# A change to a kernel

A Trainium2 kernel in raw Bass. Each change is traced through the code before it is run; then its result is given, and at the end why.

## The inputs

From the reference program:

~~~python
D_MODEL = 1024
BATCH = 1
SEQ = 512
DEPTH = 1
DEC_BATCH = 8
DEC_SEQ = 1
PAST_LEN = 1024
PAGE_SIZE = 128
N_GROUPS = 3
GROUP_WINDOWS = (128, 512, 2048)
GROUP_DILATIONS = (1, 4, 16)
HEADS_PER_GROUP = 8
HEAD_DIM = 64
ATTN_WIDTH = HEADS_PER_GROUP * HEAD_DIM
QKV_WIDTH = N_GROUPS * ATTN_WIDTH
CONV_CH = D_MODEL
CONV_WIDTH = 31
D_FF = 4 * D_MODEL
BLOCK = 128
IN_WIDTH = 3 * QKV_WIDTH + 2 * CONV_CH + 2 * D_MODEL
EPS = 1e-6
ATTN_SCALE = 1.0 / math.sqrt(HEAD_DIM)
kernel_name = "dilated_swa_conformer_conv_gated_hybrid_step"
_drawn_inputs = setup_inputs
def setup_inputs(seed: int = 0) -> dict:
    key = jax.random.key(seed)
    ks = jax.random.split(key, 24)
    f32 = jnp.float32
    nrm = lambda k, shape, scale: jax.random.normal(k, shape, f32) * scale
    inp = {}
    inp['x_prompt'] = nrm(ks[0], (BATCH, SEQ, D_MODEL), 1.0)
    inp['x_sample'] = nrm(ks[1], (DEC_BATCH, DEC_SEQ, D_MODEL), 1.0)
    for g in range(N_GROUPS):
        lb = min(GROUP_WINDOWS[g], PAST_LEN)
        shape = (DEPTH, DEC_BATCH, lb, HEADS_PER_GROUP, HEAD_DIM)
        inp['cache_k%d' % (g + 1)] = nrm(ks[2 + 2 * g], shape, 1.0)
        inp['cache_v%d' % (g + 1)] = nrm(ks[3 + 2 * g], shape, 1.0)
    inp['state_conv'] = nrm(ks[8], (DEPTH, DEC_BATCH, CONV_WIDTH - 1, CONV_CH), 0.5)
    inp['norm1_g'] = 1.0 + nrm(ks[9], (DEPTH, D_MODEL), 0.05)
    inp['w_in'] = nrm(ks[10], (DEPTH, D_MODEL, IN_WIDTH), D_MODEL ** -0.5)
    inp['q_norm_g'] = 1.0 + nrm(ks[11], (DEPTH, N_GROUPS, HEAD_DIM), 0.05)
    inp['k_norm_g'] = 1.0 + nrm(ks[12], (DEPTH, N_GROUPS, HEAD_DIM), 0.05)
    inp['conv_w'] = nrm(ks[13], (DEPTH, CONV_WIDTH, CONV_CH), CONV_WIDTH ** -0.5)
    inp['conv_b'] = nrm(ks[14], (DEPTH, CONV_CH), 0.01)
    inp['conv_ln_g'] = 1.0 + nrm(ks[15], (DEPTH, CONV_CH), 0.05)
    inp['conv_ln_b'] = nrm(ks[16], (DEPTH, CONV_CH), 0.01)
    inp['w_attn_out'] = nrm(ks[17], (DEPTH, ATTN_WIDTH, D_MODEL), ATTN_WIDTH ** -0.5)
    inp['w_conv_out'] = nrm(ks[18], (DEPTH, CONV_CH, D_MODEL), CONV_CH ** -0.5)
    inp['w_o'] = nrm(ks[19], (DEPTH, D_MODEL, D_MODEL), D_MODEL ** -0.5)
    inp['norm2_g'] = 1.0 + nrm(ks[20], (DEPTH, D_MODEL), 0.05)
    inp['w_ff1'] = nrm(ks[21], (DEPTH, D_MODEL, D_FF), D_MODEL ** -0.5)
    inp['w_ff2'] = nrm(ks[22], (DEPTH, D_FF, D_MODEL), D_FF ** -0.5)
    return inp
def setup_inputs(seed=0):
    import zlib
    import numpy as np
    out = dict(_drawn_inputs(seed))
    spreads = {}
    factors = {'q_norm_g': 8.0, 'conv_b': 8.0, 'conv_ln_g': 2.84, 'conv_ln_b': 8.0}
    for name, (base, spread) in spreads.items():
        noise = np.random.default_rng([zlib.crc32(name.encode()), seed]).standard_normal(out[name].shape)
        drawn = base * np.exp(spread * noise) if base else spread * noise
        out[name] = __import__('jax').numpy.asarray(drawn.astype(out[name].dtype))
    for name, factor in factors.items():
        out[name] = (out[name] * factor).astype(out[name].dtype)
    return out
~~~

## The kernel

This version passes the check below. Parts that the changes do not touch are left out, as marked.

~~~python
from contextlib import ExitStack
import concourse.bass as bass
from concourse import mybir
F32 = mybir.dt.float32
F32R = mybir.dt.float32r
I32 = mybir.dt.int32
ALU = mybir.AluOpType
ACT = mybir.ActivationFunctionType
AX = mybir.AxisListType
P = 128
D = 1024
KT = D // P
TP = 512
NB = TP // P
TS = 8
T = TP + TS
HT = T // 2
G = 3
# ... lines 19 to 21 left out
CW = 31
DFF = 4096
EPS = 1e-6
NEG = -1e30
LOWEST = -3e38
DIL = (1, 4, 16)
# ... lines 28 to 32 left out
COL_GB = COL_GA + D
COL_GATE_A = COL_GB + D
COL_GATE_C = COL_GATE_A + D
U_GLU = 0
U_QKV = U_GLU + 16
PER_T = 9 + 2
U_CGATE = U_QKV + 4 * PER_T
U_COUT = U_CGATE + 8
U_AOUT = U_COUT + 8
U_WO = U_AOUT + 4
U_FF = U_WO + 8
# ... lines 44 to 49 stand in the diff
    cuts, at = [], 0
    for slot in range(17):
        n = 2 if slot == 0 else 3
        cuts.append(taps[at:at + n])
        at += n
    assert at >= len(taps)
    return cuts
def build_step(nc, x_prompt, x_sample, cache_k1, cache_v1, cache_k2, cache_v2, cache_k3, cache_v3,
               state_conv, norm1_g, w_in, q_norm_g, k_norm_g, conv_w, conv_b, conv_ln_g, conv_ln_b,
               w_attn_out, w_conv_out, w_o, norm2_g, w_ff1, w_ff2,
               y_prompt, y_sample, pk1, pv1, pk2, pv2, pk3, pv3, p_conv,
# ... lines 61 to 67 left out
    with ctx:
        def sem(name):
            return ctx.enter_context(nc.semaphore(name))
        BASE = 16512
        def place(name, shape, dt, at):
            size = 4
            for n in shape[1:]:
                size *= n
            at = (at + 31) // 32 * 32
            return nc.alloc_sbuf_tensor_at(name, shape, dt, offset=BASE + at), at + size
        pos = 0
        x_high, pos = place("x_high", [P, KT, T], F32R, pos)
        x_low, pos = place("x_low", [P, KT, T], F32R, pos)
        w_raw0, pos = place("w_raw0", [P, KT, P], F32, pos)
        w_raw1, pos = place("w_raw1", [P, KT, P], F32, pos)
        w_high0, pos = place("w_high0", [P, KT, P], F32R, pos)
        w_high1, pos = place("w_high1", [P, KT, P], F32R, pos)
        w_low0, pos = place("w_low0", [P, KT, P], F32R, pos)
        w_low1, pos = place("w_low1", [P, KT, P], F32R, pos)
        w_raw, w_high, w_low = (w_raw0, w_raw1), (w_high0, w_high1), (w_low0, w_low1)
        ident, pos = place("ident", [P, P], F32, pos)
        ones, pos = place("ones", [P, P], F32, pos)
        head_ones, pos = place("head_ones", [P, P], F32, pos)
        mask, pos = place("mask", [P, G, TP], F32, pos)
        dist, pos = place("dist", [P, P], I32, pos)
        dist_mod, pos = place("dist_mod", [P, P], I32, pos)
        mod_mask, pos = place("mod_mask", [P, P], F32, pos)
        qk_gain, pos = place("qk_gain", [P, 6], F32, pos)
        NCV = CW + 4
        chan, pos = place("chan", [P, KT, NCV], F32, pos)
        C_BIAS, C_LNG, C_LNB, C_N2 = CW, CW + 1, CW + 2, CW + 3
        eps_col, pos = place("eps_col", [P, 1], F32, pos)
        credit, pos = place("credit", [P, 8], F32, pos)
        s_small, pos = place("s_small", [P, 16], F32, pos)
# ... lines 102 to 107 stand in the diff
        UW = CW - 1 + T
        U0 = pos
        u_in, pos = place("u_in", [P, KT, UW], F32, pos)
        conv, pos = place("conv", [P, KT, T], F32, pos)
        attn, pos = place("attn", [P, 4, T], F32, pos)
        QR = pos
        at = QR
        x_tok, at = place("x_tok", [P, 5, D], F32, at)
        gain1, at = place("gain1", [P, D], F32, at)
        junk, at = place("junk", [P, D], F32, at)
        xn_tok, at = place("xn_tok", [P, 2, D], F32, at)
        chan_rows, at = place("chan_rows", [NCV, D], F32, at)
        state_rows, at = place("state_rows", [120, 2, D], F32, at)
# ... lines 121 to 125 left out
        k_tok, at = place("k_tok", [P, NB, G, P], F32, at)
# ... lines 127 to 132 left out
        gate_stage = glu_sig
        GEND = at
        state, at = place("state", [P, KT, TS, CW - 1], F32, at)
        assert at <= 212863 - 64, at
        c_high, _ = place("c_high", [P, KT, T], F32R, U0)
        at = QR
        c_low, at = place("c_low", [P, KT, T], F32R, at)
        KB = at
        kbuf, at = place("kbuf", [P, TS, AW], F32, at)
        qbuf, at = place("qbuf", [P, TS, AW], F32, at)
        _, at2 = place("x_tok2_", [P, 5, D], F32, KB)
# ... lines 144 to 165 left out
        o_high = nc.alloc_sbuf_tensor_at("o_high", [P, 4, T], F32R, offset=BASE + U0 + 4 * KT * UW)
        o_low = nc.alloc_sbuf_tensor_at("o_low", [P, 4, T], F32R, offset=BASE + U0 + 4 * KT * UW + 16 * T)
# ... lines 168 to 176 left out
        assert at <= GA - 4 * KT * T, (at, GA)
        y_feat, at = place("y_feat", [P, 2, T], F32, GA + 4 * T * 8)
        y_tok, at = place("y_tok", [P, 2, NB, P], F32, at)
        ys_tok, at = place("ys_tok", [TS, 2, P], F32, at)
        assert at <= 212863 - 64, at
        ps = ctx.enter_context(nc.psum_tensor("ps", [P, 8, 512], F32))
        def pair(n):
            return ps[:, 2 * n:2 * n + 2, 0:HT]
        def halves(a):
            return a.rearrange("p (h c) -> p h c", h=2)
        gate_rows = nc.dram_tensor("gate_rows", [P, KT, T], F32).ap()
        scratch = nc.dram_tensor("new_qkv", [3, TS, G, AW], F32).ap()
        raw_full = [sem("raw_full0"), sem("raw_full1")]
        cast_done = sem("cast_done")
# ... lines 191 to 197 stand in the diff
        qkg_in = sem("qkg_in")
        consts = sem("consts")
        pool_c = sem("pool_c")
        dve_c = sem("dve_c")
        mask_done = sem("mask_done")
        x_sq = sem("x_sq")
        x_var = sem("x_var")
        x_sd = sem("x_sd")
        x_rs = sem("x_rs")
# ... lines 207 to 213 left out
        state_done = sem("state_done")
# ... lines 215 to 217 left out
        sconv = sem("sconv")
        sq_done = sem("sq_done")
        tb_full = sem("tb_full")
        tb_free = sem("tb_free")
# ... lines 222 to 234 left out
        rows_free = sem("rows_free")
# ... lines 236 to 249 left out
        gate_copied = sem("gate_copied")
# ... lines 251 to 275 left out
        s_out = sem("s_out")
# ... lines 277 to 287 left out
        hid_done = sem("hid_done")
        hid_hi = sem("hid_hi")
        hid_lo = sem("hid_lo")
# ... lines 291 to 296 stand in the diff
        new_rows = sem("new_rows")
        win = w_in[0].rearrange("(k p) n -> p k n", p=P)
        wao = w_attn_out[0].rearrange("(k p) n -> p k n", p=P)
        wco = w_conv_out[0].rearrange("(k p) n -> p k n", p=P)
        wo = w_o[0].rearrange("(k p) n -> p k n", p=P)
        wf1 = w_ff1[0].rearrange("(k p) n -> p k n", p=P)
        wf2 = w_ff2[0].rearrange("(q k p) n -> q p k n", q=4, p=P)
# ... lines 304 to 311 stand in the diff
                sp.dma_start(w_raw[a % 2][:, :, :] if dst is None else dst, src).then_inc(raw_full[a % 2], 16)
            def copy_rows(g, which, b):
                src = rows((cache_k, cache_v)[which][g])
# ... lines 315 to 317 left out
                sp.dma_start(dst[bass.ds(b, 1), 0:n, :], src[bass.ds(b, 1), skip:skip + n, :]).then_inc(copies, 16)
            for u in range(2):
                load(u, 0, 0, win[:, :, COL_GA + u * D:COL_GA + u * D + P])
            sp.dma_start(chan_rows[0:CW, :], conv_w[0]).then_inc(chan_in, 16)
            for r, vec in ((C_BIAS, conv_b), (C_LNG, conv_ln_g), (C_LNB, conv_ln_b), (C_N2, norm2_g)):
                sp.dma_start(chan_rows[r:r + 1, :], vec).then_inc(chan_in, 16)
            sp.dma_start(state_rows[:, :, :], state_conv[0].rearrange("(h b) r c -> (b r) h c", h=2)).then_inc(state_in, 16)
# ... lines 325 to 345 left out
            with sp.Fori(0, 2) as it:
                for j in range(4):
                    load(U_COUT + j, 4, it, wco[:, :, bass.ds(it * 4 * P + j * P, P)])
            with sp.Fori(0, 2) as it:
                for j in range(2):
                    load(U_AOUT + j, 2, it, wao[:, :, bass.ds(it * 4 * P + j * 2 * P, 2 * P)],
                         w_raw[j][:, :, :].rearrange("p k n -> p (k n)").rearrange("p (k n) -> p k n", k=4))
            with sp.Fori(0, 2) as it:
                for j in range(4):
                    load(U_WO + j, 4, it, wo[:, :, bass.ds(it * 4 * P + j * P, P)])
            for c in range(2):
                with sp.Fori(0, 4) as it:
                    for j in range(4):
                        load(U_FF + 32 * c + j, 4, it, wf1[:, :, bass.ds(it * 4 * P + 16 * c * P + j * P, P)])
                    copy_rows(2, 0, it + 4 * c)
                with sp.Fori(0, 4) as it:
# ... lines 362 to 367 stand in the diff
            sp.wait_ge(kv_stored, 16 * 6 * 4)
# ... lines 369 to 375 stand in the diff
            tb = [0]
            def bank():
                n = tb[0]
                tb[0] += 1
                pe.wait_ge(tb_free, cnt(TB_PER_T, n + 1))
                return 6 + n % 2
            def project(i):
                if i < 2:
                    pe.wait_ge(o_norm, cnt(8, 2))
                elif i == 2:
                    pe.wait_ge(gate_copied, cnt(2, 2))
# ... lines 387 to 399 stand in the diff
                    mm = pe.matmul(ps[:, bank(), 0:HT], head_ones[:, :], square[:, i % 2, h * HT:(h + 1) * HT], start=True, stop=True)
                mm.then_inc(tb_full, 2)
            def kv_transposes(src):
                nb = bank()
                for blk in range(NB):
                    mm = pe.transpose(ps[:, nb, blk * P:(blk + 1) * P], src[:, blk * P:(blk + 1) * P], ident[:, :])
                mm.then_inc(tb_full, 1)
            def new_transposes(srcs):
                nb = bank()
                for g in range(G):
                    mm = pe.transpose(ps[0:TS, nb, g * P:(g + 1) * P], srcs[:, g, TP:T], ident[:, :])
                mm.then_inc(tb_full, 1)
            def score(j):
                hh, b = j // 4, j % 4
                hp = slice(hh * E, (hh + 1) * E)
                if j:
                    pe.wait_ge(exp_done, cnt(8, j))
# ... lines 417 to 425 left out
            def attend(j):
# ... lines 427 to 429 left out
                pe.wait_ge(exp_done, cnt(8, j + 1))
# ... lines 431 to 434 left out
                        mm = pe.transpose(ps[:, nb, n * P:(n + 1) * P], probs[:, j % 2, c0:c0 + P], ident[:, :])
                    mm.then_inc(tb_full, 1)
# ... lines 437 to 443 stand in the diff
                    if gi + 2 < len(groups):
                        turn(gi + 2)
                    for n, (g, kb) in enumerate(groups[gi]):
                        c0 = (4 * gi + n) * P
# ... lines 448 to 457 stand in the diff
                project(i)
                if 1 <= i <= 6:
                    sums(i - 1)
            for i in (3, 4):
                if i == 3:
                    pe.wait_ge(norm_done, cnt(6, 5))
                kv_transposes(qk[:, i, :])
            project(8)
            pe.wait_ge(norm_done, cnt(6, 6))
            kv_transposes(qk[:, 5, :])
            pe.wait_ge(v_done, cnt(3, 2))
# ... lines 469 to 471 left out
            new_transposes(qk[:, 0:G, :])
            pe.wait_ge(v_done, cnt(3, 3))
# ... lines 474 to 479 stand in the diff
                    score(j + 1)
                attend(j)
            pe.wait_ge(o_norm, cnt(8, 8 + 2))
            nb = bank()
# ... lines 484 to 490 stand in the diff
                if not part:
                    pe.wait_ge(split_done, at_(a + 1 + 2, b, it))
                wh, wl = w_high[a % 2], w_low[a % 2]
                nk = KT
                if cols is not None:
                    nk = 4
                    wh = wh[:, :, :].rearrange("p k n -> p (k n)").rearrange("p (k n) -> p k n", k=4)
                    wl = wl[:, :, :].rearrange("p k n -> p (k n)").rearrange("p (k n) -> p k n", k=4)
                for k in (range(nk) if part is None else (part,)):
                    if ready is not None:
                        ready(k)
                    n0 = 0 if cols is None else cols
                    for n, (w, x) in enumerate(((wh, high), (wh, low), (wl, high))):
                        for h in range(2):
                            mm = pe.matmul(out[:, h, :], w[:, k, n0:n0 + P], x[:, k0 + k, h * HT:(h + 1) * HT],
                                           start=(first and k == 0 and n == 0), stop=(last and k == nk - 1 and n == 2))
                return mm
# ... lines 508 to 541 left out
            def tile(n, b, it):
                pe.wait_ge(tile_free, at_(n + 1, b, it))
                return pair(n % 2)
# ... lines 545 to 564 left out
            for j in range(8):
                unit(U_COUT + j, 0, 0, tile(8 + j, 0, 0), c_high, c_low,
                     ready=(lambda k: pe.wait_ge(c_low_done, k + 1)) if j == 0 else None).then_inc(unit_done, 1)
# ... lines 568 to 585 left out
            pe.wait_ge(ln_rs, 1)
            for ct in range(4):
                for b in range(TS):
# ... lines 589 to 602 stand in the diff
                for b in range(NB):
                    mm = pe.transpose(ps[:, 4 + k % 3, b * P:(b + 1) * P], x_tok2[:, b, k * P:(k + 1) * P], ident[:, :])
                mm.then_inc(xt_full, 1)
            for k in range(KT):
                mm = pe.transpose(ps[:, 7, k * TS:(k + 1) * TS], x_tok2[0:TS, NB, k * P:(k + 1) * P], ident[0:TS, 0:TS])
            mm.then_inc(xt_full, 1)
            with pe.Fori(0, 2) as it:
                for j in range(4):
                    unit(U_WO + j, 4, it, tile(24 + j, 4, it), c_high, c_low,
                         ready=(lambda k: pe.wait_ge(m_low, k + 1)) if j == 0 else None).then_inc(unit_done, 1)
            for c in range(2):
                base = U_FF + 32 * c
                tiles = 32 + 24 * c
                if c == 0:
                    for j in range(4):
                        unit(base + j, 0, 0, tile(tiles + j, 0, 0), x_high, x_low,
                             ready=(lambda k: pe.wait_ge(hn_low, k + 1)) if j == 0 else None).then_inc(unit_done, 1)
# ... lines 620 to 662 left out
        def ln_silu(act, k):
            act.wait_ge(ln_scaled, k + 1)
            act.activation(conv[:, k, :], conv[:, k, :], ACT.Silu, scale=chan[:, k, C_LNG:C_LNG + 1],
                           bias=chan[:, k, C_LNB:C_LNB + 1]).then_inc(silu_done, 1)
            act.wait_ge(silu_done, k + 1)
            act.activation(c_high[:, k, :], conv[:, k, :], ACT.Copy).then_inc(c_high_done, 1)
        def act_pair(act, cast, done, tt, t2):
            def cnt(per_t, n):
                return at_(per_t * t2 + n, 2 * per_t, tt)
            def next_cast(i):
                cast(U_QKV + PER_T * t2 + i + 2, 2 * PER_T, tt)
            tb = [0]
            def copy_bank(dst, np_, ncols, view=None):
                n = tb[0]
                tb[0] += 1
                act.wait_ge(tb_full, cnt(TB_PER_T, n + 1))
                src = ps[0:np_, 6 + n % 2, 0:ncols]
                if view:
                    src = src.rearrange("p (b c) -> p b c", c=P)
                return act.activation(dst, src, ACT.Copy)
            def root(i):
                tb[0] += 2
                act.wait_ge(tb_full, cnt(TB_PER_T, tb[0]))
                act.activation(halves(rstd[:, i % 2, :]), ps[:, 6:8, 0:HT], ACT.Ln, scale=1.0 / E, bias=eps_col[:, :]).then_inc(tb_free, 2)
# ... lines 687 to 692 stand in the diff
                    act.activation(halves(square[:, i % 2, :]), pair(i % 3), ACT.Square).then_inc(sq_done, 1)
                else:
                    act.activation(halves(v_feat[:, i - 6, :]), pair(i % 3), ACT.Copy).then_inc(v_done, 1)
                if 1 <= i <= 6:
# ... lines 697 to 705 stand in the diff
            copy_bank(new_tok[:, 0, :, :], TS, G * P, True).then_inc(tb_free, 1)
            copy_bank(v_tok[:, :, 2, :], P, 512, True).then_inc(tb_free, 1)
            copy_bank(new_tok[:, 1, :, :], TS, G * P, True).then_inc(tb_free, 1)
            copy_bank(new_tok[:, 2, :, :], TS, G * P, True).then_inc(tb_free, 1)
            def exponent(j):
                b = j % 4
                act.wait_ge(max_done, cnt(8, j + 1))
# ... lines 713 to 720 left out
            for j in range(8):
                b = j % 4
                n = (min(b, 1) + 1) + 2 * (b + 1)
                for c0 in range(0, n, 4):
                    m = min(4, n - c0)
# ... lines 726 to 734 stand in the diff
        def _(act):
            def cast(a, b, it):
                act.wait_ge(raw_full[a % 2], at_(16 * (a // 2 + 1), 8 * b, it))
                act.wait_ge(unit_done, at_(a + 1, b, it))
# ... lines 739 to 754 stand in the diff
            act.activation(chan[:, :, :], ps[:, 3, 0:KT * NCV], ACT.Copy).then_inc(chan_done, 1)
            for i in range(5):
                n = P if i < NB else TS
                act.wait_ge(x_tr, i + 1)
                act.activation(x_high[:, :, i * P:i * P + n],
                               ps[:, 2 * (i % 2):2 * (i % 2) + 2, :].rearrange("p h (k c) -> p (h k) c", k=4)[:, :, 0:n],
                               ACT.Copy).then_inc(x_high_done, 1)
            act.wait_ge(state_tr, 1)
            act.activation(state[:, :, :, :].rearrange("p (h k) b r -> p h (k b r)", h=4), ps[:, 4:8, 0:480], ACT.Copy).then_inc(state_done, 1)
            with act.Fori(0, 4) as it:
                for j in range(4):
                    cast(U_GLU + j + 2, 4, it)
                    if j % 2:
                        done(U_GLU + j, 4, it)
                        act.wait_ge(u_done, at_(j // 2 + 1, 2, it))
                        act.activation(halves(glu_sig[:, j // 2, :]), pair(j), ACT.Sigmoid).then_inc(glu_sig_done, 1)
# ... lines 771 to 867 left out
        def x_part(dve, i):
            n = P if i < NB else TS
            dve.wait_ge(x_high_done, i + 1)
            dve.tensor_tensor(x_low[:, :, i * P:i * P + n],
                              ps[:, 2 * (i % 2):2 * (i % 2) + 2, :].rearrange("p h (k c) -> p (h k) c", k=4)[:, :, 0:n],
                              x_high[:, :, i * P:i * P + n].bitcast(F32), ALU.subtract).then_inc(x_low_done, 1)
# ... lines 874 to 896 left out
        def dve_pair(dve, split, tt, t2):
            def cnt(per_t, n):
                return at_(per_t * t2 + n, 2 * per_t, tt)
# ... lines 900 to 902 left out
            def taps(slot):
                for tile, k in cuts[slot]:
                    n = tt * 4 + 2 * t2 + tile
                    before = at_(8 * GLU_TAPS + per_t * t2 + made[0] - 1, 2 * per_t, tt)
                    tap(dve, n, k, before)
                    made[0] += 1
            def norm(i):
                dve.wait_ge(rs_done, cnt(6, i + 1))
                dve.scalar_tensor_tensor(halves(qk[:, i, :]), pair(i % 3), qk_gain[:, i:i + 1], halves(rstd[:, i % 2, :]),
                                         ALU.mult, ALU.mult).then_inc(norm_done, 1)
            for i in range(9):
# ... lines 914 to 920 stand in the diff
                dve.memset(job_sum[:, j % 2, 0:3], 0.0)
                for g in range(G):
                    n = (min(b, 1) + 1 if g == 0 else b + 1) * P
                    dve.tensor_tensor_reduce(ps[:, g, 512 - n:512], ps[:, g, 512 - n:512], mask[:, g, 512 - n:512], 1.0,
                                             LOWEST, ALU.add, ALU.max, job_max[:, j % 2, g:g + 1]).then_inc(masked, 1)
                dve.wait_ge(masked, cnt(24, 3 * j + 3))
                dve.tensor_reduce(job_max[:, j % 2, 3:4], job_max[:, j % 2, 0:3], AX.X, ALU.max, negate=True).then_inc(max_done, 1)
            def finish(j):
                dve.wait_ge(exp_done, cnt(8, j + 1))
                dve.tensor_reduce(job_sum[:, j % 2, 3:4], job_sum[:, j % 2, 0:3], AX.X, ALU.add).then_inc(sum_done, 1)
                dve.wait_ge(sum_done, cnt(8, j + 1))
                dve.reciprocal(job_sum[:, j % 2, 3:4], job_sum[:, j % 2, 3:4]).then_inc(rsum_done, 1)
                dve.wait_ge(rsum_done, cnt(8, j + 1))
                dve.wait_ge(o_done, cnt(8, j + 1))
# ... lines 935 to 947 stand in the diff
                dve.wait_ge(cast_done, at_(a + 1, b, it))
                dve.tensor_tensor(w_low[a % 2][:, :, :], w_raw[a % 2][:, :, :], w_high[a % 2][:, :, :].bitcast(F32),
                                  ALU.subtract).then_inc(split_done, 1)
            def done(a, b, it):
                dve.wait_ge(unit_done, at_(a + 1 + 2, b, it))
            for i, (s, n) in enumerate(((split_done, 2), (unit_done, 2), (tile_free, 2), (tb_free, 2),
                                        (o_norm, 2), (u_done, 2), (y_copied, 2), (rows_free, 1))):
                dve.memset(credit[:, i:i + 1], 0.0).then_inc(s, n)
            dve.memset(s_small[:, 3:4], 0.0).then_inc(gate_copied, 2)
# ... lines 957 to 974 stand in the diff
                    split(1, 0, 0)
                if i >= 1:
                    x_part(dve, i - 1)
            x_part(dve, 4)
            dve.wait_ge(qkg_in, 16 * 12)
# ... lines 980 to 985 stand in the diff
            with dve.Fori(0, 4) as it:
                for j in range(4):
                    split(U_GLU + j + 2, 4, it)
                    n = it * 2 + j // 2
                    if j % 2:
                        dve.wait_ge(glu_sig_done, at_(j // 2 + 1, 2, it))
                        dve.tensor_tensor(halves(u_in[:, bass.ds(n, 1), CW - 1:UW].rearrange("p o c -> p (o c)")), pair(j - 1),
                                          halves(glu_sig[:, j // 2, :]), ALU.mult).then_inc(u_done, 1)
                        dve.wait_ge(u_done, at_(j // 2 + 1 + 2, 2, it))
                        glu_taps(n, j // 2, 0, it)
                        if j == 3:
# ... lines 997 to 1025 stand in the diff
            for j in range(8):
                split(U_CGATE + j + 2, 0, 0)
                if j in (0, 1):
                    dve.wait_ge(mean_done, 1)
                    for k in range(4 * j, 4 * (j + 1)):
                        dve.tensor_tensor(halves(conv[:, k, :]), halves(conv[:, k, :]), ps[:, 4:6, 0:HT], ALU.subtract).then_inc(centred, 1)
                if j in (1, 2):
                    for k in range(4 * (j - 1), 4 * j):
# ... lines 1034 to 1036 left out
                        else:
                            dve.wait_ge(csq_sum, k)
                            dve.tensor_tensor(ln_sum[:, :], ln_sum[:, :], ln_sq[:, k % 4, :], ALU.add).then_inc(csq_sum, 1)
                if j == 3:
                    dve.wait_ge(ln_rs, 1)
                if j in (3, 4):
                    for k in range(4 * (j - 3), 4 * (j - 2)):
                        dve.tensor_tensor(conv[:, k, :], conv[:, k, :], ln_rstd[:, :], ALU.mult).then_inc(ln_scaled, 1)
# ... lines 1045 to 1049 left out
            for j in range(8):
                if j == 0:
                    dve.wait_ge(tile_free, 8 + 2)
                split(U_COUT + j + 2, 0, 0)
                done(U_COUT + j, 0, 0)
                gc = halves(gate_c[:, j, :])
                dve.tensor_tensor(gc, pair(j % 2), gc, ALU.mult).then_inc(tile_free, 1)
                if j == 2:
                    dve.wait_ge(s_ptc, 2)
                    dve.wait_ge(v_in[1], 16)
                    for h in range(2):
                        qh = by_head(qbuf, P, 4 * h, 4 * h + 4)
                        dve.tensor_tensor(qh, qh, prob_of(1, P, 4 * h, 4 * h + 4), ALU.mult).then_inc(v_sum, 1)
                if j in (4, 5):
                    h = j - 4
                    dve.wait_ge(v_weighted, 1)
# ... lines 1066 to 1072 stand in the diff
                    dve.tensor_tensor(qh, qh, by_head(kbuf2, SROWS[2], 0, TS), ALU.add).then_inc(v_sum, 1)
                if j == 3:
                    dve.wait_ge(o_high_done, 1)
                    dve.tensor_tensor(o_low[:, :, 0:TP], attn[:, :, 0:TP], o_high[:, :, 0:TP].bitcast(F32), ALU.subtract).then_inc(o_low_done, 1)
                if j == 0:
                    dve.wait_ge(s_tr, 1)
                    dve.reduce_max(s_small[0:64, 4:5], ps[0:64, 4, 0:SKEYS], AX.X).then_inc(s_mx, 1)
                    dve.wait_ge(s_mx, 1)
                    dve.tensor_scalar(s_small[0:64, 5:6], s_small[0:64, 4:5], -1.0, None, ALU.mult).then_inc(s_mx, 1)
                    dve.wait_ge(s_exp, 1)
                    dve.reciprocal(s_small[0:64, 7:8], s_small[0:64, 6:7]).then_inc(s_rs, 1)
                    dve.wait_ge(s_rs, 1)
                    dve.tensor_scalar(s_prob[:, :], s_prob[:, :], s_small[0:64, 7:8], None, ALU.mult).then_inc(s_pn, 1)
            dve.wait_ge(o_high_done, 2)
            dve.tensor_tensor(o_low[:, :, TP:T], attn[:, :, TP:T], o_high[:, :, TP:T].bitcast(F32), ALU.subtract).then_inc(o_low_done, 1)
            dve.wait_ge(agate_done, KT)
            with dve.Fori(0, 2) as it:
                for j in range(2):
                    split(U_AOUT + j + 2, 2, it)
                    done(U_AOUT + j, 2, it)
                    for c in range(2):
# ... lines 1094 to 1100 stand in the diff
                        dve.tensor_tensor(c_low[:, bass.ds(it * 4 + n, 1), :], gate_a[:, bass.ds(it * 4 + n, 1), :],
                                          c_high[:, bass.ds(it * 4 + n, 1), :].bitcast(F32), ALU.subtract).then_inc(m_low, 1)
            with dve.Fori(0, 2) as it:
                for j in range(4):
                    split(U_WO + j + 2, 4, it)
                    done(U_WO + j, 4, it)
                    dve.wait_ge(xt_copied, KT + 1)
                    n = bass.ds(it * 4 + j, 1)
                    dve.tensor_tensor(halves(h_feat[:, n, :].rearrange("p o c -> p (o c)")), pair(j % 2),
                                      halves(x_feat[:, n, :].rearrange("p o c -> p (o c)")), ALU.add).then_inc(tile_free, 1)
                    dve.wait_ge(tile_free, at_(24 + j + 1 + 2, 4, it))
                    dve.wait_ge(hn_high, at_(j + 1, 4, it))
                    dve.scalar_tensor_tensor(x_low[:, n, :].rearrange("p o c -> p (o c)"), h_feat[:, n, :].rearrange("p o c -> p (o c)"),
                                             chan[:, n, C_N2:C_N2 + 1].rearrange("p o c -> p (o c)"),
                                             x_high[:, n, :].bitcast(F32).rearrange("p o c -> p (o c)"), ALU.mult, ALU.subtract).then_inc(hn_low, 1)
# ... lines 1116 to 1155 left out
        def _(pool):
# ... lines 1157 to 1267 left out
            pool.tensor_tensor(vb, vb, prob_of(0, P, 0, TS), ALU.mult).then_inc(v_weighted, 1)
# ... lines 1269 to 1271 left out
            pool.tensor_tensor(vb, vb, prob_of(2, SROWS[2], 0, TS), ALU.mult).then_inc(v_weighted, 1)
# ... lines 1273 to 1275 left out
            pool.dma_start(x_tok2[:, 0:NB, :], x_prompt[0].rearrange("(b p) d -> p b d", p=P)).then_inc(x2_in, 16)
            pool.dma_start(x_tok2[0:TS, NB, :], x_sample.rearrange("b s d -> (b s) d")).then_inc(x2_in, 16)
            for n in range(KT):
                pool.wait_ge(tile_free, 16 + n + 1 + 2)
                pool.tensor_tensor(gate_a[:, n, :], gate_a[:, n, :], gate_c[:, n, :], ALU.add).then_inc(merged, 1)
            for k in range(KT):
                pool.wait_ge(hsq_done, k + 1)
                if k == 0:
                    pool.tensor_copy(h_ss[:, :], h_sq[:, 0, :]).then_inc(hss_sum, 1)
                else:
                    pool.wait_ge(hss_sum, k + 2)
# ... lines 1287 to 1293 stand in the diff
                pool.dma_start(ys[:, n * P:(n + 1) * P], ys_tok[:, n % 2, :]).then_inc(y_out[n % 2], 16)
def at_(a, b=0, it=0):
    return a + b * it if b else a
_INS = ['x_prompt', 'x_sample', 'cache_k1', 'cache_v1', 'cache_k2', 'cache_v2', 'cache_k3', 'cache_v3', 'state_conv',
        'norm1_g', 'w_in', 'q_norm_g', 'k_norm_g', 'conv_w', 'conv_b', 'conv_ln_g', 'conv_ln_b', 'w_attn_out',
        'w_conv_out', 'w_o', 'norm2_g', 'w_ff1', 'w_ff2']
_OUTS = [(1, TP, D), (TS, 1, D),
         (1, 1, 128, HEADS, E), (1, 1, 128, HEADS, E), (1, 1, TP, HEADS, E), (1, 1, TP, HEADS, E),
         (1, 1, TP, HEADS, E), (1, 1, TP, HEADS, E), (1, 1, CW - 1, D),
         (1, TS, 128, HEADS, E), (1, TS, 128, HEADS, E), (1, TS, 512, HEADS, E), (1, TS, 512, HEADS, E),
         (1, TS, 1025, HEADS, E), (1, TS, 1025, HEADS, E), (1, TS, CW - 1, D)]
# ... lines 1305 to 1320 left out
~~~

## The check

Each version is built for the chip and then run in the instruction-level simulator with its race detector on. The run must end, and the outputs must be finite and agree with the reference within bounds. A version can fail by a data race, a semaphore race, a deadlock, NaN or inf, wrong values, a read of memory that it has not written, or a refusal by the build. The simulator fills memory that was never written with NaN and refuses most reads of bytes that still belong to an earlier tile.

## Change 1, to the kernel above

~~~diff
--- before.py
+++ after.py
@@ -44,6 +44,8 @@
 UNITS = U_FF + 64
 GLU_TAPS = 8
 SLOT_TAPS = 3
+GATE_PARTS = ((1, 1), (1, 1), (1, 0), (1, 0), (1, 1), (1, 0), (1, 0), (1, 1))
+GATE_JOB = (1, 7)
 TB_PER_T = 38
 def conv_schedule():
     taps = [(tile, tap) for tap in range(GLU_TAPS, CW) for tile in range(2)]
@@ -102,6 +104,7 @@
         pool_mark, pos = place("pool_mark", [P, 2], F32, pos)
         x_ss, pos = place("x_ss", [P, 5], F32, pos)
         x_rstd, pos = place("x_rstd", [P, 5], F32, pos)
+        x_rinv, pos = place("x_rinv", [P, 5], F32, pos)
         job_max, pos = place("job_max", [P, 2, 4], F32, pos)
         job_sum, pos = place("job_sum", [P, 2, 4], F32, pos)
         pos = (pos + 31) // 32 * 32
@@ -191,7 +194,7 @@
         split_done = sem("split_done")
         unit_done = sem("unit_done")
         tile_free = sem("tile_free")
-        x_in = sem("x_in")
+        x_in = [sem("x_in%d" % i) for i in range(5)]
         gain_in = sem("gain_in")
         chan_in = sem("chan_in")
         state_in = sem("state_in")
@@ -291,6 +294,7 @@
         y_tr = sem("y_tr")
         y_copied = sem("y_copied")
         y_half = sem("y_half")
+        y_last = sem("y_last")
         y_out = [sem("y_out0"), sem("y_out1")]
         copies = sem("copies")
         conv_out = sem("conv_out")
@@ -304,8 +308,9 @@
         block = ctx.enter_context(nc.Block())
         @block.sync
         def _(sp):
-            sp.dma_start(x_tok[:, 0:NB, :], x_prompt[0].rearrange("(b p) d -> p b d", p=P)).then_inc(x_in, 16)
-            sp.dma_start(x_tok[0:TS, NB, :], x_sample.rearrange("b s d -> (b s) d")).then_inc(x_in, 16)
+            for b in range(NB):
+                sp.dma_start(x_tok[:, b, :], x_prompt[0, b * P:(b + 1) * P, :]).then_inc(x_in[b], 16)
+            sp.dma_start(x_tok[0:TS, NB, :], x_sample.rearrange("b s d -> (b s) d")).then_inc(x_in[NB], 16)
             sp.dma_start(gain1[:, :], norm1_g.to_broadcast([P, D])).then_inc(gain_in, 16)
             def load(a, b, it, src, dst=None):
                 sp.wait_ge(split_done, at_(a + 1, b, it))
@@ -362,6 +367,14 @@
                     for j in range(4):
                         load(U_FF + 32 * c + 16 + j, 4, it,
                              wf2[2 * c + j % 2][:, :, bass.ds(it * 2 * P + (j // 2) * P, P)])
+            yp = y_prompt[0].rearrange("(b p) d -> p b d", p=P)
+            ys = y_sample.rearrange("b s d -> (b s) d")
+            for n in (6, 7):
+                sp.wait_ge(y_half, n + 1)
+                sp.dma_start(yp[:, :, n * P:(n + 1) * P], y_tok[:, n % 2, :, :]).then_inc(y_last, 16)
+                sp.wait_ge(y_copied, n + 1 + 2)
+                sp.dma_start(ys[:, n * P:(n + 1) * P], ys_tok[:, n % 2, :]).then_inc(y_last, 16)
+            sp.wait_ge(y_last, 16 * 4)
             sp.wait_ge(copies, 16 * 48)
             sp.wait_ge(new_rows, 16 * 7)
             sp.wait_ge(conv_out, 16 * 2)
@@ -369,7 +382,7 @@
             sp.wait_ge(new_stored, 16 * 3 * 4)
             sp.wait_ge(gates_stored, 16 * 4)
             for slot in range(2):
-                sp.wait_ge(y_out[slot], 16 * 2 * 4)
+                sp.wait_ge(y_out[slot], 16 * 2 * 3)
         def qkv_pair(pe, unit, tt, t2):
             def cnt(per_t, n):
                 return at_(per_t * t2 + n, 2 * per_t, tt)
@@ -387,13 +400,16 @@
                 else:
                     pe.wait_ge(norm_done, cnt(6, i - 2))
                 unit(U_QKV + PER_T * t2 + i, 2 * PER_T, tt, pair(i % 3), x_high, x_low).then_inc(unit_done, 1)
-            def gate_part(j, second):
-                k = 2 * (j % 4) + second
-                if k == 0:
-                    pe.wait_ge(gate_copied, cnt(2, j // 4 + 2))
-                mm = unit(U_QKV + PER_T * t2 + 9 + j // 4, 2 * PER_T, tt, pair(2), x_high, x_low, part=k)
-                if k == KT - 1:
-                    mm.then_inc(unit_done, 1)
+            gate_at = [0]
+            def gate_parts(count):
+                for _ in range(count):
+                    f, k = gate_at[0] // KT, gate_at[0] % KT
+                    gate_at[0] += 1
+                    if k == 0:
+                        pe.wait_ge(gate_copied, cnt(2, f + 2))
+                    mm = unit(U_QKV + PER_T * t2 + 9 + f, 2 * PER_T, tt, pair(2), x_high, x_low, part=k)
+                    if k == KT - 1:
+                        mm.then_inc(unit_done, 1)
             def sums(i):
                 pe.wait_ge(sq_done, cnt(6, i + 1))
                 for h in range(2):
@@ -437,7 +453,7 @@
                 base = tb[0]
                 for gi in range(min(2, len(groups))):
                     turn(gi)
-                gate_part(j, 0)
+                gate_parts(GATE_PARTS[j][0])
                 pe.wait_ge(o_norm, cnt(8, j + 2))
                 for gi in range(len(groups)):
                     pe.wait_ge(tb_free, cnt(TB_PER_T, base + gi + 1 + 2))
@@ -448,10 +464,10 @@
                         mm = pe.matmul(ps[:, 3, 0:E], probs_t[:, j % 2, c0:c0 + P], v_tok[:, kb, g, hh * E:(hh + 1) * E],
                                        start=(gi == 0 and n == 0), stop=(4 * gi + n == len(bl) - 1))
                     if gi == 0 and len(groups) > 1:
-                        gate_part(j, 1)
+                        gate_parts(GATE_PARTS[j][1])
                 mm.then_inc(o_done, 1)
                 if len(groups) == 1:
-                    gate_part(j, 1)
+                    gate_parts(GATE_PARTS[j][1])
             for i in range(8):
                 if i == 2:
                     pe.wait_ge(u_done, 8 + 2)
@@ -474,6 +490,7 @@
             kv_transposes(v_feat[:, 2, :])
             new_transposes(qk[:, G:2 * G, :])
             new_transposes(v_feat[:, :, :])
+            gate_parts(4)
             pe.wait_ge(tb_free, cnt(TB_PER_T, 19 + 2))
             for j in range(8):
                 if j < 7:
@@ -484,7 +501,7 @@
             for b in range(NB):
                 mm = pe.transpose(ps[:, nb, b * P:(b + 1) * P], o_tok[:, b, :], ident[:, :])
             mm.then_inc(tb_full, 1)
-            assert tb[0] == TB_PER_T, tb
+            assert tb[0] == TB_PER_T and gate_at[0] == 2 * KT
         @block.tensor
         def _(pe):
             def unit(a, b, it, out, high, low, ready=None, k0=0, first=True, last=True, cols=None, part=None):
@@ -589,14 +606,18 @@
                     mm = pe.matmul(ps[:, 6, ct * TS + b:ct * TS + b + 1], qbuf[:, b, ct * P:(ct + 1) * P], ones[:, 0:1],
                                    start=True, stop=True)
             mm.then_inc(s_pv, 1)
+            pe.wait_ge(tile_free, 16 + 2)
+            pe.wait_ge(s_out, 1)
             with pe.Fori(0, 2) as it:
                 for j in range(2):
                     for c in range(2):
-                        mm = unit(U_AOUT + j, 2, it, tile(16 + 2 * j + c, 4, it), o_high, o_low, cols=c * P,
+                        n = 2 * j + c
+                        pe.wait_ge(tile_free, at_(16 + n - 1, 4, it))
+                        mm = unit(U_AOUT + j, 2, it, pair(n), o_high, o_low, cols=c * P,
                                   ready=(lambda k: pe.wait_ge(o_low_done, 2)) if j == 0 and c == 0 else None)
                     mm.then_inc(unit_done, 1)
             pe.wait_ge(x2_in, 32)
-            pe.wait_ge(s_out, 1)
+            pe.wait_ge(tile_free, 24 + 2)
             for k in range(KT):
                 if k >= 3:
                     pe.wait_ge(xt_copied, k - 2)
@@ -687,6 +708,10 @@
                 act.wait_ge(tb_free, cnt(TB_PER_T, tb[0] + 2))
                 act.activation(rstd[:, i % 2, :], rstd[:, i % 2, :], ACT.Exp, scale=-0.5).then_inc(rs_done, 1)
             for i in range(9):
+                if i == 8:
+                    act.wait_ge(rows_free, cnt(1, 1))
+                    copy_bank(k_tok[:, :, 0, :], P, 512, True).then_inc(tb_free, 1)
+                    copy_bank(k_tok[:, :, 1, :], P, 512, True).then_inc(tb_free, 1)
                 next_cast(i)
                 done(U_QKV + PER_T * t2 + i, 2 * PER_T, tt)
                 if i < 6:
@@ -697,9 +722,6 @@
                     if i >= 3:
                         act.wait_ge(norm_done, cnt(6, i - 2))
                     root(i - 1)
-            act.wait_ge(rows_free, cnt(1, 1))
-            copy_bank(k_tok[:, :, 0, :], P, 512, True).then_inc(tb_free, 1)
-            copy_bank(k_tok[:, :, 1, :], P, 512, True).then_inc(tb_free, 1)
             copy_bank(k_tok[:, :, 2, :], P, 512, True).then_inc(tb_free, 1)
             copy_bank(v_tok[:, :, 0, :], P, 512, True).then_inc(tb_free, 1)
             copy_bank(v_tok[:, :, 1, :], P, 512, True).then_inc(tb_free, 1)
@@ -726,9 +748,10 @@
                     copy_bank(probs_t[:, j % 2, c0 * P:(c0 + m) * P], P, m * P).then_inc(tb_free, 1)
                 if j + 1 < 8:
                     exponent(j + 1)
-                if j % 4 == 3:
-                    next_cast(9 + j // 4)
-                    act.activation(halves(gate_stage[:, j // 4, :]), pair(2), ACT.Copy).then_inc(gate_copied, 1)
+                if j in GATE_JOB:
+                    f = GATE_JOB.index(j)
+                    next_cast(9 + f)
+                    act.activation(halves(gate_stage[:, f, :]), pair(2), ACT.Copy).then_inc(gate_copied, 1)
             copy_bank(attn[:, bass.ds(tt * 2 + t2, 1), 0:TP].rearrange("p o c -> p (o c)"), P, 512).then_inc(tb_free, 1)
             assert tb[0] == TB_PER_T, tb
         @block.scalar
@@ -739,16 +762,19 @@
                 act.activation(w_high[a % 2][:, :, :], w_raw[a % 2][:, :, :], ACT.Copy).then_inc(cast_done, 1)
             def done(a, b, it):
                 act.wait_ge(unit_done, at_(a + 1 + 2, b, it))
-            act.wait_ge(x_in, 32)
             act.wait_ge(consts, 1)
             act.wait_ge(dve_c, 1)
             for i in range(5):
                 n = P if i < NB else TS
+                act.wait_ge(x_in[i], 16)
                 if i:
                     act.wait_ge(x_sq, i)
                 act.activation(junk[0:n, :], x_tok[0:n, i, :], ACT.Square, accum_out=x_ss[0:n, i:i + 1]).then_inc(x_sq, 1)
-            act.wait_ge(x_var, 1)
-            act.activation(x_rstd[:, :], x_rstd[:, :], ACT.Sqrt).then_inc(x_sd, 1)
+                if i:
+                    act.wait_ge(x_var, i)
+                    act.activation(x_rstd[:, i - 1:i], x_rstd[:, i - 1:i], ACT.Sqrt).then_inc(x_sd, 1)
+            act.wait_ge(x_var, 5)
+            act.activation(x_rstd[:, 4:5], x_rstd[:, 4:5], ACT.Sqrt).then_inc(x_sd, 1)
             cast(0, 0, 0)
             cast(1, 0, 0)
             act.wait_ge(chan_tr, 1)
@@ -914,7 +940,8 @@
                 split(U_QKV + PER_T * t2 + i + 2, 2 * PER_T, tt)
                 if 1 <= i <= 6:
                     norm(i - 1)
-                taps(i)
+                if i < 8:
+                    taps(i)
             def maximum(j):
                 b = j % 4
                 dve.wait_ge(scores, cnt(8, j + 1))
@@ -935,13 +962,14 @@
                 dve.tensor_scalar(o_tok[:, j % 4, (j // 4) * E:(j // 4 + 1) * E], ps[:, 3, 0:E], job_sum[:, j % 2, 3:4],
                                   None, ALU.mult).then_inc(o_norm, 1)
             maximum(0)
+            taps(8)
             for j in range(8):
                 if j + 1 < 8:
                     maximum(j + 1)
                 taps(9 + j)
                 finish(j)
-                if j % 4 == 3:
-                    split(U_QKV + PER_T * t2 + 9 + j // 4 + 2, 2 * PER_T, tt)
+                if j in GATE_JOB:
+                    split(U_QKV + PER_T * t2 + 9 + GATE_JOB.index(j) + 2, 2 * PER_T, tt)
         @block.vector
         def _(dve):
             def split(a, b, it):
@@ -957,18 +985,22 @@
             dve.memset(s_small[:, 0:1], 0.0).then_inc(hid_done, 2)
             dve.memset(s_small[:, 1:2], 0.0).then_inc(hss_sum, 2)
             dve.memset(x_ss[:, :], 1.0).then_inc(dve_c, 1)
-            dve.wait_ge(x_sq, 5)
             dve.wait_ge(dve_c, 1)
-            dve.tensor_scalar(x_rstd[:, :], x_ss[:, :], 1.0 / D, EPS, ALU.mult, ALU.add).then_inc(x_var, 1)
-            dve.wait_ge(x_sd, 1)
-            dve.reciprocal(x_ss[:, :], x_rstd[:, :]).then_inc(x_rs, 1)
-            dve.wait_ge(x_rs, 1)
+            def x_variance(i):
+                dve.wait_ge(x_sq, i + 1)
+                dve.tensor_scalar(x_rstd[:, i:i + 1], x_ss[:, i:i + 1], 1.0 / D, EPS, ALU.mult, ALU.add).then_inc(x_var, 1)
+            x_variance(0)
             dve.wait_ge(gain_in, 16)
             for i in range(5):
                 n = P if i < NB else TS
+                if i + 1 < 5:
+                    x_variance(i + 1)
+                dve.wait_ge(x_sd, i + 1)
+                dve.reciprocal(x_rinv[:, i:i + 1], x_rstd[:, i:i + 1]).then_inc(x_rs, 1)
+                dve.wait_ge(x_rs, i + 1)
                 if i >= 2:
                     dve.wait_ge(x_tr, i - 1)
-                dve.scalar_tensor_tensor(xn_tok[0:n, i % 2, :], x_tok[0:n, i, :], x_ss[0:n, i:i + 1], gain1[0:n, :],
+                dve.scalar_tensor_tensor(xn_tok[0:n, i % 2, :], x_tok[0:n, i, :], x_rinv[0:n, i:i + 1], gain1[0:n, :],
                                          ALU.mult, ALU.mult).then_inc(x_scaled, 1)
                 if i == 1:
                     split(0, 0, 0)
@@ -980,6 +1012,24 @@
             dve.tensor_scalar(qk_gain[:, 0:G], qk_gain[:, 0:G], E ** -0.5, None, ALU.mult).then_inc(mask_done, 1)
             dve.wait_ge(chan_done, 1)
             dve.wait_ge(pool_c, 11)
+            n = 1
+            for g in (1, 2):
+                dve.tensor_scalar(dist_mod[:, :], dist[:, :], DIL[g] - 1, None, ALU.bitwise_and).then_inc(mask_done, 1)
+                dve.wait_ge(mask_done, n + 1)
+                dve.tensor_scalar(mod_mask[:, :], dist_mod[:, :], 0.0, NEG, ALU.is_gt, ALU.mult).then_inc(mask_done, 1)
+                dve.wait_ge(mask_done, n + 2)
+                dve.tensor_copy(mask[:, g, 0:3 * P].rearrange("p (b c) -> p b c", b=3), bass.AP(mod_mask, 0, [[P, P], [0, 3], [1, P]])).then_inc(mask_done, 1)
+                dve.tensor_tensor(mask[:, g, 3 * P:4 * P], mod_mask[:, :], mask[:, 0, 3 * P:4 * P], ALU.min).then_inc(mask_done, 1)
+                n += 4
+                dve.wait_ge(mask_done, n)
+            dve.wait_ge(state_done, 1)
+            sc = conv[:, :, TP:T]
+            taps_b = bass.AP(chan, 0, [[KT * NCV, P], [NCV, KT], [0, TS], [1, CW - 1]])
+            last_b = bass.AP(chan, CW - 1, [[KT * NCV, P], [NCV, KT], [0, TS]])
+            bias_b = bass.AP(chan, C_BIAS, [[KT * NCV, P], [NCV, KT], [0, TS]])
+            dve.tensor_tensor(state[:, :, :, :], state[:, :, :, :], taps_b, ALU.mult).then_inc(sconv, 1)
+            dve.wait_ge(sconv, 1)
+            dve.tensor_reduce(sc, state[:, :, :, :], AX.X, ALU.add).then_inc(sconv, 1)
             def glu_taps(n, second, part, it):
                 for k in range(part * GLU_TAPS // 2, (part + 1) * GLU_TAPS // 2):
                     tap(dve, n, k, at_(second * GLU_TAPS + k, 2 * GLU_TAPS, it))
@@ -997,29 +1047,11 @@
                             glu_taps(n, 1, 1, it)
                     elif j == 2:
                         glu_taps(it * 2, 0, 1, it)
-            dve.wait_ge(state_done, 1)
-            sc = conv[:, :, TP:T]
-            taps_b = bass.AP(chan, 0, [[KT * NCV, P], [NCV, KT], [0, TS], [1, CW - 1]])
-            last_b = bass.AP(chan, CW - 1, [[KT * NCV, P], [NCV, KT], [0, TS]])
-            bias_b = bass.AP(chan, C_BIAS, [[KT * NCV, P], [NCV, KT], [0, TS]])
-            dve.tensor_tensor(state[:, :, :, :], state[:, :, :, :], taps_b, ALU.mult).then_inc(sconv, 1)
-            dve.wait_ge(sconv, 1)
-            dve.tensor_reduce(sc, state[:, :, :, :], AX.X, ALU.add).then_inc(sconv, 1)
             dve.tensor_tensor(glu_sig[:, 0, 0:64].rearrange("p (k b) -> p k b", k=KT), u_in[:, :, CW - 1 + TP:UW], last_b, ALU.mult).then_inc(sconv, 1)
             dve.wait_ge(sconv, 3)
             dve.tensor_tensor(sc, sc, glu_sig[:, 0, 0:64].rearrange("p (k b) -> p k b", k=KT), ALU.add).then_inc(sconv, 1)
             dve.wait_ge(sconv, 4)
             dve.tensor_tensor(sc, sc, bias_b, ALU.add).then_inc(sconv, 1)
-            n = 1
-            for g in (1, 2):
-                dve.tensor_scalar(dist_mod[:, :], dist[:, :], DIL[g] - 1, None, ALU.bitwise_and).then_inc(mask_done, 1)
-                dve.wait_ge(mask_done, n + 1)
-                dve.tensor_scalar(mod_mask[:, :], dist_mod[:, :], 0.0, NEG, ALU.is_gt, ALU.mult).then_inc(mask_done, 1)
-                dve.wait_ge(mask_done, n + 2)
-                dve.tensor_copy(mask[:, g, 0:3 * P].rearrange("p (b c) -> p b c", b=3), bass.AP(mod_mask, 0, [[P, P], [0, 3], [1, P]])).then_inc(mask_done, 1)
-                dve.tensor_tensor(mask[:, g, 3 * P:4 * P], mod_mask[:, :], mask[:, 0, 3 * P:4 * P], ALU.min).then_inc(mask_done, 1)
-                n += 4
-                dve.wait_ge(mask_done, n)
             with dve.Fori(0, 2) as tt:
                 for t2 in range(2):
                     dve_pair(dve, split, tt, t2)
@@ -1066,7 +1098,7 @@
                     dve.wait_ge(v_sum, 2)
                     qh = by_head(qbuf, P, 4 * h, 4 * h + 4)
                     dve.tensor_tensor(qh, qh, by_head(kbuf, P, 4 * h, 4 * h + 4), ALU.add).then_inc(v_sum, 1)
-                if j == 7:
+                if j == 6:
                     dve.wait_ge(v_weighted, 2)
                     dve.wait_ge(v_sum, 4)
                     qh = by_head(qbuf, SROWS[2], 0, TS)
@@ -1094,7 +1126,7 @@
                         n = 2 * j + c
                         ga3 = gate_a[:, bass.ds(it * 4 + n, 1), :]
                         ga = halves(ga3.rearrange("p o c -> p (o c)"))
-                        dve.tensor_tensor(ga, pair(c), ga, ALU.mult).then_inc(tile_free, 1)
+                        dve.tensor_tensor(ga, pair(n), ga, ALU.mult).then_inc(tile_free, 1)
                     for c in range(2):
                         n = 2 * j + c
                         dve.wait_ge(m_high, at_(n + 1, 4, it))
@@ -1287,7 +1319,7 @@
                     pool.tensor_tensor(h_ss[:, :], h_ss[:, :], h_sq[:, k % 2, :], ALU.add).then_inc(hss_sum, 1)
             yp = y_prompt[0].rearrange("(b p) d -> p b d", p=P)
             ys = y_sample.rearrange("b s d -> (b s) d")
-            for n in range(8):
+            for n in range(6):
                 pool.wait_ge(y_half, n + 1)
                 pool.wait_ge(y_copied, n + 1 + 2)
                 pool.dma_start(yp[:, :, n * P:(n + 1) * P], y_tok[:, n % 2, :, :]).then_inc(y_out[n % 2], 16)
~~~

### Trace

1. The hunks in order.
- Constants `GATE_PARTS` and `GATE_JOB = (1, 7)`.
- New buffer `x_rinv` [P, 5].
- `x_in` becomes five semaphores; `y_last` is new.
- SP loads x in four block DMAs plus the sample rows.
- SP takes output tiles 6 and 7; the `y_out` waits drop to 3 rounds.
- PE `gate_part` becomes the counter-driven `gate_parts`, on pair(2), banks 4 and 5, called per job and four times before the jobs, with an assert on `gate_at`.
- The attention output projection uses four pairs, banks 0 to 7, with its own `tile_free` waits; `s_out` is waited for earlier.
- ACT takes two `k_tok` copies at i == 8, moves the gate copies, and interleaves Square and Sqrt on `x_sq`, `x_var`, `x_sd`.
- DVE delays `taps(8)`, moves the gate splits, makes the x variance per column, moves the masks and the state convolution ahead of the GLU loop, moves a sample add from j == 7 to j == 6, and reads `pair(n)`.
- Pool stores tiles 0 to 5 only.

2. Gate counts. The parts per job are 2, 2, 1, 1, 2, 1, 1, 2, which makes 12, and 4 before them gives 16 = 2 * KT. Gate 0 has 4 parts early and finishes with jobs 0 and 1. Gate 1 runs over jobs 2 to 7 with 1+1+2+1+1+2 = 8. `GATE_JOB` therefore matches the jobs where each gate ends, and the assert holds.

3. Could the early gate 0 overwrite banks 4 and 5 while `project(8)`'s result is unread? 8 % 3 = 2, so the pair is the same. `pe.wait_ge(v_done, cnt(3, 3))` stands before `kv_transposes(v_feat[:, 2, :])`, and ACT raises it on reading pair(2). Gate 1 part 0 waits for `gate_copied` at 3, which is the credit of 2 plus gate 0's copy. ACT makes that copy in job 1 after `exponent(2)`, and PE needs nothing later from ACT before it. No cycle is found here.

4. Do the bank turns of the `k_tok` copies still match? Roots 0 to 5 use 12 turns, and i = 7 uses none. `k_tok` 0 and 1 are turns 13 and 14, and PE issues `kv_transposes` for i = 3 and 4 before `project(8)`. The order is unchanged. Who raises `rows_free` beyond its credit of 1 is left out.

5. The x phase, ACT side, run by hand. i = 0: wait `x_in[0]`, Square, `x_sq` 1. i = 1: Square, `x_sq` 2, wait `x_var` 1, Sqrt of column 0, `x_sd` 1. i = 2: Square, `x_sq` 3, wait `x_var` 2, `x_sd` 2. i = 3: Square, `x_sq` 4, wait `x_var` 3, `x_sd` 3. i = 4: Square, `x_sq` 5, wait `x_var` 4. Then `act.wait_ge(x_var, 5)`, the last Sqrt, and only then `cast(0, 0, 0)` and `cast(1, 0, 0)`.

6. The DVE side. Before the loop, `x_variance(0)` gives `x_var` 1. i = 0: `x_variance(1)` needs `x_sq` 2 and gives `x_var` 2; `x_sd` 1 is met; reciprocal and scale follow. i = 1: `x_variance(2)` needs `x_sq` 3 and gives `x_var` 3; `x_sd` 2 is met; column 1 is scaled. Next comes `if i == 1: split(0, 0, 0)`, whose first act is `dve.wait_ge(cast_done, at_(a + 1, b, it))`, that is `cast_done >= 1`.

7. Can `cast_done` reach 1 at that point? Its increment is in ACT's `cast`: `act.activation(w_high[a % 2]...).then_inc(cast_done, 1)`. It is absent from the credit list, which holds `split_done`, `unit_done`, `tile_free`, `tb_free`, `o_norm`, `u_done`, `y_copied` and `rows_free`; the separate memsets printed raise `gate_copied`, `hid_done`, `hss_sum` and `dve_c`. The first cast on ACT lies behind `x_var` 4 and `x_var` 5. Those two come from `x_variance(3)` and `x_variance(4)`, which DVE issues in trips i = 2 and i = 3, both after `split(0, 0, 0)`.

8. Is there a way around? ACT stops in trip i = 4 at `act.wait_ge(x_var, 4)` while the value is 3. DVE stops in trip i = 1 at `cast_done >= 1` while the value is 0. Each engine has its own in-order instruction stream, so neither can step past its wait. In the old code ACT did all five Squares, DVE formed the whole variance at once before its loop, and ACT reached the casts without needing anything from inside the DVE loop. The per-column variance moved increments 4 and 5 behind the split. The cycle closes on every schedule, whatever the DMA timing.

9. Remaining places, briefly. `x_rinv` is written per column before its read, with `x_rs` i + 1 waited for. Column 4 below row 8 holds 1.0 from the memset, so it is finite. The state convolution reads `state` after `state_done` and `chan` after `chan_done`; `sconv` counts 1 and 2 early, 3 to 5 late, and the waits agree. The mask lines keep their counts from n = 1.

10. The output projection writes pair(n) with n = 0 to 3. At it = 0 and n = 0, `tile_free` 16 + 2 has been waited for before the loop. In the loop, 16 + n - 1 + 4·it equals credit 2 plus 13 + n + 4·it tiles freed, which for it = 1, n = 0 is 17 tiles: output tile 0, the last user of pair(0), is freed. Banks 4 to 7 also serve the sample path, and `s_out` is now waited for before the loop. `tile_free` 24 + 2 is waited for before the transposes reuse them.

11. The output stores: Pool takes six tiles, three per slot, matching `16 * 2 * 3`, and SP takes four DMAs, matching `16 * 4`. SP waits `y_half` n + 1 and `y_copied` n + 3 before the respective reads.

12. Weighing. The stall of steps 5 to 8 is certain and lies in the first phase, before any projection. Nothing printed ahead of it races: each Square and Sqrt column is ordered by `x_sq`, `x_var` and `x_sd`. The forecast is a deadlock between ACT at `x_var` 4 and DVE at `cast_done` 1.

Verdict before the run: it deadlocks (chance of passing: 2 in 100).

### Result

The version deadlocked.

~~~text
DeadlockException: Deadlock detected!
simulate(): machine quiescent with 29 timeline(s) still parked — deadlock:
  core 0 I-10251: parked on SemWait { wait: SyncWait { sync_type: semaphore, id: 134, ant_name: Some("sconv"), wait_mode: sem_ge_imm, wait_value: Some(5), wait_reg: None }, receive_overhead_ns: 35 }
  core 0 I-147: parked on SemWait { wait: SyncWait { sync_type: semaphore, id: 103, ant_name: Some("split_done"), wait_mode: sem_ge_imm, wait_value: Some(3), wait_reg: None }, receive_overhead_ns: 0 }
  core 0 I-5799: parked on SemWait { wait: SyncWait { sync_type: semaphore, id: 120, ant_name: Some("x_var"), wait_mode: sem_ge_imm, wait_value: Some(4), wait_reg: None }, receive_overhead_ns: 8 }
  core 0 I-7198: parked on SemWait { wait: SyncWait { sync_type: semaphore, id: 102, ant_name: Some("cast_done"), wait_mode: sem_ge_imm, wait_value: Some(1), wait_reg: None }, receive_overhead_ns: 7 }
[cut]
~~~

## Trying a fix

Steps 5 to 8 hold: `x_var` 4 is ACT's wait and `cast_done` 1 is DVE's in `split(0, 0, 0)`. The cut message adds dependents. The repair must issue variances 3 and 4 before that split, since `x_part(dve, 0)` and likely `x_tr` also need ACT past its casts.

~~~diff
--- before.py
+++ after.py
@@ -994,5 +994,5 @@
             for i in range(5):
                 n = P if i < NB else TS
-                if i + 1 < 5:
+                if i < 2:
                     x_variance(i + 1)
                 dve.wait_ge(x_sd, i + 1)
@@ -1004,4 +1004,6 @@
                                          ALU.mult, ALU.mult).then_inc(x_scaled, 1)
                 if i == 1:
+                    x_variance(3)
+                    x_variance(4)
                     split(0, 0, 0)
                     split(1, 0, 0)
~~~

DVE now gives `x_var` 3 before scaling column 1, then 4 and 5 as `x_sq` reaches 4 and 5. ACT needs nothing else from DVE before its casts, so the cycle is open and each column is still formed once. The first failure hid everything later: the moved masks, gate parts, four-pair projection and final stores. SP's reading of `y_tok` after `y_half` alone rests on left-out lines and is the main risk, but the printed counts agree. Chance of passing: 73 in 100.

The patched version passed the check.

The pass confirms the cure in the simulator (the patched version was not run on a chip): the cycle is opened, not masked. All five variances stay per column, but scaling columns 2 to 4 still follows the wait for the last x block. To gain that overlap, neither the splits nor the `x_part` calls could stay in that loop ahead of variances 3 and 4 as ACT is now ordered, since both need ACT work that follows its wait for `x_var` 5. Reordering them would be another repair; the "must" of the try holds only as ACT is now ordered. The `x_tr` remark and the `y_tok` risk were guesses at left-out lines.

## Why change 1 failed

Each engine runs its own stream in order, and an unmet wait stops it. In the kernel before the change one `tensor_scalar` formed every column before the DVE loop, so ACT reached its casts without anything from inside that loop. The Trainium skill's "Debugging Trainium Hangs" lists unsatisfiable semaphore waits as a cause of hangs, so a chip would hang too (not run).

The trace in hindsight. Steps 5 to 8 decided the case, and they hold. Step 1's summary is loose: `gate_parts(4)` before the jobs is one call for four parts, not four calls. Step 4 left the raiser of `rows_free` beyond its credit open because those lines are left out. The deadlock comes too early to test steps 3, 4, 10 and 11. The patched version keeps the gate, projection and store changes unaltered, and its pass settles those doubts for the check, though not for a chip.

To carry over. When a whole-tensor step between two engines is split into per-column handshakes inside existing loops, list every other wait in those loops and check that its increment does not lie, directly or through another engine, behind a wait for something that the waiting engine issues only later, whether that wait stands inside the other engine's loop or after it.
